# Hybrid SSM and sparse-attention block with gated convolutional feed-forward layer

A Trainium2 kernel in Tile, and a series of changes to it. Each change is traced through the code, then its result is given.

The kernel works through a list of weight steps: `nc.sync` loads a `raw` tile, ScalarE rounds it into an F32R `hi` tile, VectorE writes the remainder into a `lo` tile, and TensorE multiplies both with activations that are split in the same way. Trip `i` of the main loop issues loads up to step `i + LOADS`, from trip 3 on prepares steps up to `i + AHEAD`, and then turns to the matmuls of `steps[i]`, so four steps can hold weights at once and `SPLITS` is 4. Sums gather in one-bank PSUM tiles from `mm_bank` and `aux_bank`, and each group's `evac` moves them to SBUF. Smaller work such as attention, scans and transposes sits in generators on `aux`, which are advanced between steps. Tile derives the semaphores from the order in which the code touches each tile, and while `pin` is not empty the calls through `V`, `A` and `T` are kept in program order.

## The inputs

The reference program's inputs, by name, type and shape:

~~~text
x: float32 [1, 256, 2048]
mix_norm_w: float32 [1, 2048]
w_in: float32 [1, 2048, 10320]
ssm_conv_w: float32 [1, 4, 3072]
ssm_conv_b: float32 [1, 3072]
ssm_dt_bias: float32 [1, 32]
ssm_a_log: float32 [1, 32]
ssm_d: float32 [1, 32]
ssm_norm_w: float32 [1, 2048]
cmp_pos_k: float32 [1, 32, 128]
cmp_w1_k: float32 [1, 4096, 256]
cmp_w2_k: float32 [1, 256, 128]
cmp_pos_v: float32 [1, 32, 128]
cmp_w1_v: float32 [1, 4096, 256]
cmp_w2_v: float32 [1, 256, 128]
attn_norm_w: float32 [1, 2048]
w_out: float32 [1, 4096, 2048]
ffn_norm_w: float32 [1, 2048]
w_up: float32 [1, 2048, 11264]
ffn_conv_w: float32 [1, 3, 11264]
ffn_conv_b: float32 [1, 11264]
w_down: float32 [1, 5632, 2048]
final_norm_w: float32 [2048]
~~~

## The kernel

This version passes the check below. Parts that the changes do not touch are left out, as marked.

~~~python
import math
from collections import deque
from contextlib import ExitStack
import concourse.bass as bass
import concourse.tile as tile
from concourse import mybir
from concourse.masks import make_identity
from concourse._compat import with_exitstack
F32 = mybir.dt.float32
F32R = mybir.dt.float32r
AF = mybir.ActivationFunctionType
ALU = mybir.AluOpType
AX = mybir.AxisListType
P = 128
D = 2048
L = 256
NT = 2
DFF = 5632
NK = D // P
NH = 16
NG = 4
NCMP = 15
NHID = 256
NSH = 32
EPS = 1e-6
AHEAD, LOADS, WARM, FILL = 3, 7, 7, 4
RAWS, SPLITS, LATE = 4, 4, 4
R_SSM = 1.5
RATE = {"b": 2, "c": 2, "dt": 2, "x": 2, "ck": 1, "cv": 1, "q": 1.45, "z": 1.45}
PLAN = "b0 b1 c0 c1 x0 dt x1 x2 x3 x4 x5 x6 x7 kc0 kc1 vc0 vc1 ks0+ks1|ck vs kw0+kw1|cv vw " \
       "q0 q1 q2 q3 z0 z1 q4 q5 z2 z3 q6 q7 z4 z5 z6 z7"
NEG = -1e30
SCALE = 128 ** -0.5
C_Z, C_XS, C_B, C_C, C_DT, C_Q = 0, 2048, 4096, 4608, 5120, 5152
C_KC, C_VC, C_KS, C_VS, C_KW, C_VW, C_GL = 7200, 7712, 8224, 8736, 9248, 9760, 10272
@with_exitstack
def hymba_kernel(
    ctx: ExitStack,
    tc: tile.TileContext,
    x, mix_norm_w, w_in, ssm_conv_w, ssm_conv_b, ssm_dt_bias, ssm_a_log, ssm_d, ssm_norm_w,
    cmp_pos_k, cmp_w1_k, cmp_w2_k, cmp_pos_v, cmp_w1_v, cmp_w2_v, attn_norm_w, w_out,
    ffn_norm_w, w_up, ffn_conv_w, ffn_conv_b, w_down, final_norm_w, out,
):
    nc = tc.nc
    x, out = x[0], out[0]
    w_in, w_out, w_up, w_down = w_in[0], w_out[0], w_up[0], w_down[0]
    const = ctx.enter_context(tc.tile_pool(name="const", bufs=1))
    gp = ctx.enter_context(tc.tile_pool(name="gp", bufs=1))
    stage = ctx.enter_context(tc.tile_pool(name="stage", bufs=3))
    tmp = ctx.enter_context(tc.tile_pool(name="tmp", bufs=2))
    mmp = ctx.enter_context(tc.tile_pool(name="mmp", bufs=4, space=bass.MemoryType.PSUM))
    auxp = ctx.enter_context(tc.tile_pool(name="auxp", bufs=4, space=bass.MemoryType.PSUM))
    dram = ctx.enter_context(tc.tile_pool(name="dram", bufs=1, space=bass.MemoryType.DRAM))
    def big(slot, shape, dtype, name):
        return gp.tile(shape, dtype, tag=f"G{slot}", name=name)
    def wide(slot, shape, dtype, name):
        return gp.tile(shape, dtype, tag=f"H{slot}", name=name)
    def mm_bank():
        return mmp.tile([P, 512], F32, tag="mm", name="mm")
    def aux_bank():
        return auxp.tile([P, 512], F32, tag="aux", name="aux")
    def t256(tag, bufs=2):
        return tmp.tile([P, L], F32, tag=tag, name=tag, bufs=bufs)
    class Pinned:
        def __init__(self, eng):
            self.eng = eng
        def __getattr__(self, name):
            fn = getattr(self.eng, name)
            if not pin:
                return fn
            return lambda *a, **kw: tc.keep_in_program_order(fn(*a, **kw))
    pin = []
    V, A, T = Pinned(nc.vector), Pinned(nc.scalar), Pinned(nc.tensor)
    def split(hi, lo, src):
        A.activation(hi, src, AF.Copy)
        V.tensor_tensor(lo, src, hi.bitcast(F32), op=ALU.subtract)
    def split_scaled(hi, lo, src, col):
        A.activation(hi, src, AF.Copy, scale=col)
        V.scalar_tensor_tensor(lo, src, col, hi.bitcast(F32), op0=ALU.mult, op1=ALU.subtract)
    warm_t = big(33, [P, P], F32, "warm_t")
    V.memset(warm_t, 1.0)
    xin = []
    def load_xin(q):
        xt = big(16 + q, [P, NT, 512], F32, f"x_{q}")
        nc.sync.dma_start(xt, x.rearrange("(t p) c -> p t c", p=P)[:, :, q * 512:(q + 1) * 512])
        xin.append(xt)
    load_xin(0)
    mrow = big(20, [NK, P], F32, "mrow")
    A.dma_start(mrow, mix_norm_w[0].rearrange("(r c) -> r c", c=P))
    ident = const.tile([P, P], F32, name="ident")
    make_identity(nc, ident)
    sqrt_set = const.tile([P, 1], F32, name="sqrt_set")
    V.memset(sqrt_set, 1.0)
    eps_t = const.tile([P, 1], F32, name="eps_t")
    V.memset(eps_t, EPS)
    tri = const.tile([P, P], F32, name="tri")
    nc.gpsimd.memset(tri, 1.0)
    nc.gpsimd.affine_select(tri, tri, pattern=[[1, P]], compare_op=ALU.is_ge, fill=0.0, base=0, channel_multiplier=-1)
    t31 = const.tile([P, 1], F32, name="t31")
# ... lines 100 to 102 left out
    for t in range(NT):
        ns = t + 1
        d_ = const.tile([P, 16 + 256 * ns], F32, name=f"dm{t}")
# ... lines 106 to 113 left out
    ones = const.tile([P, 1], F32, name="ones")
    nc.gpsimd.memset(ones, 1.0)
    def load_sqrt(src):
        A.activation(sqrt_set, src, AF.Sqrt)
    load_sqrt(sqrt_set)
    def rsqrt_parts(ssq, n, name, more=None):
        v = const.tile([P, n], F32, name=f"{name}_v")
        r = const.tile([P, n], F32, name=f"{name}_r")
        q = const.tile([P, n], F32, name=f"{name}_q")
        A.activation(r, ssq, AF.Sqrt, bias=eps_t if more is None else more, scale=1.0 / D)
        V.tensor_scalar(v, ssq, 1.0 / D, EPS if more is None else more, op0=ALU.mult, op1=ALU.add)
        V.reciprocal(r, r)
        if n == 1:
            V.scalar_tensor_tensor(q, r, v, r, op0=ALU.mult, op1=ALU.mult)
        else:
            V.tensor_tensor(q, r, r, op=ALU.mult)
            V.tensor_tensor(q, q, v, op=ALU.mult)
        V.tensor_scalar(q, q, -0.5, 1.5, op0=ALU.mult, op1=ALU.add)
        return r, q
    def rsqrt_mean(ssq, n, name):
        r, q = rsqrt_parts(ssq, n, name)
        V.tensor_tensor(r, r, q, op=ALU.mult)
        return r
    hc = [wide(i, [P, 4, 2, L], F32R, f"hcat{i}") for i in range(4)]
    hcat = lambda k: hc[k // 4][:, k % 4]
    mixc = const.tile([P, NK], F32, name="mixc")
    def warm_up(n):
        warm = aux_bank()
        for i in range(n):
            T.matmul(warm[:, 0:P], warm_t, warm_t, start=True, stop=True)
    def mix_columns():
        ps = aux_bank()
        T.transpose(ps[:, 0:NK], mrow, ident[0:NK, 0:NK])
        V.tensor_copy(mixc, ps[:, 0:NK])
    xpart = const.tile([P, NT, 4], F32, name="xpart")
    r1, r1bc = [], []
    def square_x(qs):
        for q in qs:
            sq = big(30, [P, 512], F32, "xsqa")
            A.activation(sq, xin[q][:, 0], AF.Square, accum_out=xpart[:, 0, q:q + 1])
            x_ = xin[q][:, 1]
            sq = big(31, [P, 512], F32, "xsqv")
            V.scalar_tensor_tensor(sq, x_, 1.0, x_, op0=ALU.mult, op1=ALU.mult, accum_out=xpart[:, 1, q:q + 1])
    def root_x():
        tot = const.tile([P, NT], F32, name="xss")
        V.tensor_reduce(tot, xpart, axis=AX.X, op=ALU.add)
        r1.append(rsqrt_mean(tot, NT, "r1"))
    def spread_root():
        ps = aux_bank()
        for t in range(NT):
            T.matmul(ps[:, t * P:(t + 1) * P], r1[0][:, t:t + 1].to_broadcast([P, P]), ident, start=True, stop=True)
        r1bc.append(t256("gate", 2))
        V.tensor_copy(r1bc[0], ps[:, 0:256])
    def split_x(ks):
        for k in ks:
            ps = aux_bank()
            c = (k % 4) * P
            for t in range(NT):
                T.transpose(ps[:, t * P:(t + 1) * P], xin[k // 4][:, t, c:c + P], ident)
            split_scaled(hcat(k)[:, 0], hcat(k)[:, 1], ps[:, 0:256], mixc[:, k:k + 1])
    prm = const.tile([P, 584], F32, name="prm")
    O_CW, O_CB, O_SN, O_AN, O_FN, O_PK, O_PV, O_FW, O_FB = 0, 96, 120, 136, 152, 168, 200, 232, 496
    pcol = lambda i: prm[:, i:i + 1]
    dtb = const.tile([NSH, 1], F32, name="dtb")
    nA = const.tile([NSH, 1], F32, name="nA")
    drow = const.tile([P, NSH], F32, name="drow")
    dcol = const.tile([P, NK], F32, name="dcol")
# ... lines 181 to 221 left out
    def drain():
        while aux:
            tick(1)
    def exhaust(gen):
        for _ in gen:
            pass
    def capture(fn, *a, **kw):
        k = len(steps)
        fn(*a, **kw)
        sub = steps[k:]
        del steps[k:]
        return sub
    def interleave(a, b):
        for s_, t_ in zip(a, b):
            steps.extend((s_, t_))
    class Step:
        pass
    def add_chunk(pieces, nk, ncol, mm, post=None, ticks=2, pre=None):
        kh = nk // 2
        for hf in range(2):
            s = Step()
            def load(hf=hf, s=s):
                raw = stage.tile([P, 1024], F32, tag="raw", name="raw", bufs=RAWS)
                s.raw = raw[:, :kh * ncol].rearrange("p (k c) -> p k c", k=kh)
                for dst, src in pieces(s.raw, hf * kh, kh):
                    nc.sync.dma_start(dst, src)
            def prep_hi(s=s):
                hi = stage.tile([P, 1024], F32R, tag="hi", name="whi", bufs=SPLITS)
                hv = hi[:, :kh * ncol].rearrange("p (k c) -> p k c", k=kh)
                if s is steps[0]:
                    for i in (0, 2):
                        split_x(range(i, i + 2))
                        A.activation(hv[:, i:i + 2], s.raw[:, i:i + 2], AF.Copy)
                else:
                    A.activation(hv, s.raw, AF.Copy)
                s.w = [hv]
            def prep_lo(s=s):
                lo = stage.tile([P, 1024], F32R, tag="lo", name="wlo", bufs=SPLITS)
                lv = lo[:, :kh * ncol].rearrange("p (k c) -> p k c", k=kh)
                V.tensor_tensor(lv, s.raw, s.w[0].bitcast(F32), op=ALU.subtract)
                s.w.append(lv)
            s.load = load
            s.prep = prep_hi, prep_lo
            s.mm = lambda s=s, hf=hf: mm(hf, s.w)
            s.mm_pass = lambda p_, s=s, hf=hf: mm(hf, s.w, passes=(p_,))
            s.post = post if hf == 1 else None
            s.pre = pre if hf == 0 else None
            s.ticks = ticks
            steps.append(s)
    def chan_pair(src, k_of, evac, nk=NK, ticks=2, pre=None):
        st = {}
        for kk in range(0, nk, 8):
            def mm(hf, w, kk=kk, passes=(0, 1)):
                hv, lv = w
                if kk == 0 and hf == 0 and 0 in passes:
                    st["ps"] = [mm_bank(), mm_bank()]
                ks = [(kl, kk + hf * 4 + kl) for kl in range(4)]
                for kl, k in ks if 0 in passes else ():
                    for c in range(2):
                        T.matmul(st["ps"][c], hv[:, kl, c * P:(c + 1) * P], k_of(k), start=(k == 0), stop=False)
                for c in range(2) if 1 in passes else ():
                    for kl, k in ks:
                        T.matmul(st["ps"][c][:, 256:512], lv[:, kl, c * P:(c + 1) * P], k_of(k)[:, 0, :],
                                 start=False, stop=(k == nk - 1))
            def post():
                for c in range(2):
                    evac(c, st["ps"][c])
            add_chunk(lambda rv, k0, n, kk=kk: [(rv, src[(kk + k0) * P:(kk + k0 + n) * P, :].rearrange("(k p) c -> p k c", p=P))],
                      8, 256, mm, post if kk + 8 == nk else None, ticks, pre if kk == 0 else None)
    def join(ps, scale=None, out_=None):
        rt = t256("rt")
        u = t256("u") if out_ is None else out_
        if scale is None:
            A.activation(rt, ps[:, 256:512], AF.Copy)
            V.tensor_tensor(u, ps[:, 0:256], rt, op=ALU.add)
        else:
            A.activation(rt, ps[:, 256:512], AF.Copy, scale=scale)
            V.scalar_tensor_tensor(u, ps[:, 0:256], scale, rt, op0=ALU.mult, op1=ALU.add)
        return u
    def tok_group(src, nk, act, evac, ticks=2):
        st = {}
        for kk in range(0, nk, 4):
            def mm(hf, w, kk=kk, ts=range(NT)):
                hv, lv = w
                if kk == 0 and hf == 0:
                    st["ps"] = [mm_bank() for _ in range(NT)]
                ks = [(kl, kk + hf * 2 + kl) for kl in range(2)]
                for t in ts:
                    for kl, k in ks:
                        for hl in range(2):
                            T.matmul(st["ps"][t], act(k)[:, hl, t * P:(t + 1) * P], hv[:, kl],
                                     start=(k == 0 and hl == 0), stop=False)
                for t in ts:
                    for kl, k in ks:
                        T.matmul(st["ps"][t], act(k)[:, 0, t * P:(t + 1) * P], lv[:, kl],
                                 start=False, stop=(k == nk - 1))
            def post():
                for t in range(NT):
                    evac(t, st["ps"][t])
            add_chunk(lambda rv, k0, n, kk=kk: [(rv, src[(kk + k0) * P:(kk + k0 + n) * P, :].rearrange("(k p) c -> p k c", p=P))],
                      4, 512, mm, post if kk + 4 >= nk else None, ticks)
        return st
    tokp = const.tile([P, NT, 112], F32, name="tokp")
# ... lines 325 to 327 left out
    acum_d = dram.tile([NSH, L], F32, name="acum_d")
    def dt_softplus(t80):
        dw = big(31, [NSH, 4, L], F32, "dtw")
        xb, m, z2, p_ = (dw[:, i] for i in range(4))
        ow = big(32, [NSH, 2, L], F32, "dtw2")
        e, ones_r = ow[:, 0], ow[:, 1]
        V.memset(ones_r, 1.0)
        A.activation(xb, t80[0:32], AF.Identity, bias=dtb)
        V.tensor_scalar(m, xb, 0.0, None, op0=ALU.max)
        A.activation(e, xb, AF.Abs)
        yield
        A.activation(e, e, AF.Exp, scale=-1.0)
        tc.keep_in_program_order(nc.scalar.activation(nA, nA, AF.Exp))
        V.tensor_scalar(nA, nA, -1.0, None, op0=ALU.mult)
        V.tensor_scalar(z2, e, 2.0, None, op0=ALU.add)
        V.reciprocal(z2, z2)
        V.tensor_tensor(e, e, z2, op=ALU.mult)
        V.tensor_tensor(z2, e, e, op=ALU.mult)
        V.tensor_scalar(p_, z2, 1.0 / 17, None, op0=ALU.mult)
        yield
        for n in (15, 13, 11):
            V.scalar_tensor_tensor(p_, p_, 1.0 / n, z2, op0=ALU.add, op1=ALU.mult)
        yield
        for n in (9, 7, 5, 3):
            V.scalar_tensor_tensor(p_, p_, 1.0 / n, z2, op0=ALU.add, op1=ALU.mult)
        yield
        V.scalar_tensor_tensor(p_, p_, 1.0, e, op0=ALU.add, op1=ALU.mult)
        V.scalar_tensor_tensor(m, p_, 2.0, m, op0=ALU.mult, op1=ALU.add)
        V.tensor_scalar(xb, m, nA, None, op0=ALU.mult)
        V.tensor_tensor_scan(e, ones_r, xb, 0.0, op0=ALU.mult, op1=ALU.add)
        A.dma_start(acum_d, e)
        yield
        ps = aux_bank()
        for t in range(NT):
            b = t * 144
            sl = slice(t * P, (t + 1) * P)
            T.transpose(ps[:, b:b + 32], m[:, sl], ident[0:32, 0:32])
            T.transpose(ps[:, b + 32:b + 64], e[:, sl], ident[0:32, 0:32])
            T.transpose(ps[:, b + 64:b + 144], t80[0:80, sl], ident[0:80, 0:80])
        pv = ps[:, 0:288].rearrange("p (t c) -> p t c", t=2)
        V.tensor_copy(tokp[:, :, 0:64], pv[:, :, 0:64])
        A.activation(gates, pv[:, :, 96:144], AF.Exp, scale=-1.0)
        V.tensor_scalar(gates, gates, 1.0, None, op0=ALU.add)
        V.reciprocal(gates, gates)
        V.tensor_scalar(gates[:, 0, 0:16], gates[:, 0, 0:16], t31, None, op0=ALU.mult)
        yield
    dst = {}
    def dt_mm(hf, w):
        hv, lv = w
        if hf == 0:
            dst["ps"] = mm_bank()
        for kl in range(8):
            k = hf * 8 + kl
            T.matmul(dst["ps"][0:80], hv[:, kl], hcat(k), start=(k == 0), stop=False)
            T.matmul(dst["ps"][0:80, 256:512], lv[:, kl], hcat(k)[:, 0], start=False, stop=(k == NK - 1))
    def dt_post():
        ps = dst["ps"]
        rt, u = t256("rt"), big(33, [P, L], F32, "t80")
        A.activation(rt[0:80], ps[0:80, 256:512], AF.Copy)
        V.tensor_tensor(u[0:80], ps[0:80, 0:256], rt[0:80], op=ALU.add)
        V.tensor_tensor(u[0:80], u[0:80], r1bc[0][0:80], op=ALU.mult)
        aux.append(dt_softplus(u))
    def dt_job():
        add_chunk(lambda rv, k0, n: [(rv[:, :, 0:32], w_in[k0 * P:(k0 + n) * P, C_DT:C_DT + 32].rearrange("(k p) c -> p k c", p=P)),
                              (rv[:, :, 32:80], w_in[k0 * P:(k0 + n) * P, C_GL:C_GL + 48].rearrange("(k p) c -> p k c", p=P))],
                  16, 80, dt_mm, dt_post)
    def join_x(ps, scale=None, out_=None):
        u = join(ps, scale, out_)
        V.tensor_tensor(u, u, r1bc[0], op=ALU.mult)
        return u
    def conv_ssm(ps, i):
        u = join_x(ps)
        acc = t256("acc")
        A.activation(acc, u, AF.Identity, bias=pcol(O_CB + i), scale=pcol(O_CW + 72 + i))
        for j in range(1, 4):
            V.scalar_tensor_tensor(acc[:, j:], u[:, :L - j], pcol(O_CW + (3 - j) * 24 + i), acc[:, j:],
                                   op0=ALU.mult, op1=ALU.add)
        return acc
    bc = [big(12 + g, [P, 2, 2, L], F32R, f"bc{g}") for g in range(NG)]
    cbt = []
    def cb_group(g):
        if g % 2 == 0:
            cbt.append(big(29 + g // 2, [P, 2, 384], F32, f"cbt{g // 2}"))
        for st in range(2):
            ps = aux_bank()
            b_ = bc[g][:, 0, :, st * P:(st + 1) * P]
            T.matmul(ps, b_[:, 0], bc[g][:, 1], start=True, stop=False)
            T.matmul(ps[:, 256:512], b_[:, 1], bc[g][:, 1, 0], start=False, stop=True)
            rt = t256("rt")
            cv = cbt[g // 2][:, g % 2]
            n = L - st * P
            A.activation(rt[:, :n], ps[:, 256 + st * P:512], AF.Copy)
# ... lines 420 to 422 left out
    def bc_evac(which, g0):
        def evac(c, ps):
            g = g0 + c
            acc = conv_ssm(ps, 16 + which * 4 + g)
            A.activation(acc, acc, AF.Silu)
            split(bc[g][:, which, 0], bc[g][:, which, 1], acc)
            if which == 1:
                aux.append(cb_group(g))
        return evac
# ... lines 432 to 483 left out
        def evac(c, ps):
            i = pr * 2 + c
            acc = conv_ssm(ps, i)
            if i % 4 == 0:
                xs.append(big(8 + i // 4, [P, 4, L], F32, f"xs{i // 4}"))
            A.activation(xs[i // 4][:, i % 4], acc, AF.Silu)
            if i % 4 == 3:
                ssm_gens.append(make_xdt(i // 4))
                aux.append(ssm_gens[-1])
            if i == 15:
                ssm_gens.append(ssm_heads())
                aux.append(ssm_gens[-1])
# ... lines 496 to 500 left out
    def kc_evac(which, g0):
        def evac(c, ps):
            g = g0 + c
            if g == 0:
                kcv[which] = big(31 + which, [P, NG, L], F32, f"kcv{which}")
            join_x(ps, out_=kcv[which][:, g])
            if g == 3:
                kv_done.append(which)
                if which == 0 or 0 in cmp_done:
                    queue_blocks(which)
        return evac
    blk = [None] * 4
    def queue_blocks(which):
        blk_gen.append(blocks(which))
        aux.appendleft(blk_gen[which])
    def blocks(which):
        pos = O_PK if which == 0 else O_PV
        kv = kcv[which].rearrange("p g (m b) -> p b g m", b=16)
        for qd in range(4):
            bt = big(12 + qd, [P, 8, 2, 60], F32R, f"blk{which}{qd}")
            blk[qd] = bt
            bf = tmp.tile([P, 512], F32, tag="w512", name="blkf", bufs=1)[:, 0:480].rearrange("p (b r) -> p b r", b=8)
# ... lines 523 to 526 left out
            split(bt[:, :, 0], bt[:, :, 1], bf)
            yield
    def kx_evac(b, g0):
        def evac(c, ps):
            g = g0 + c
            if kcat[g] is None:
                kt = big(20 + g, [P, 2, 528], F32R, f"kcat{g}")
                V.memset(kt[:, :, 15:16].bitcast(F32), 0.0)
                kcat[g] = kt
            u = join_x(ps).rearrange("p (s k) -> p s k", s=2)
            dv_ = [kcat[g][:, hl, 16:528].rearrange("p (s b k) -> p s b k", s=2, b=2)[:, :, b] for hl in range(2)]
            split(dv_[0], dv_[1], u)
        return evac
    def cmp_job(which, w1, ticks):
        st = {}
        w1v = w1[0].rearrange("(o d) c -> d o c", d=P)
        for qd in range(4):
            def mm(hf, w, qd=qd):
                hv, lv = w
                if qd == 0 and hf == 0:
                    st["ps"] = aux_bank()
                for i in range(4):
                    pos = qd * 8 + hf * 4 + i
                    b_ = blk[qd][:, hf * 4 + i]
                    if pos == 0:
                        T.matmul(st["ps"][0:120, 0:256], b_, hv[:, i], start=True, stop=False)
                    T.matmul(st["ps"][0:60, 0:256], b_[:, 0], lv[:, i], start=False, stop=False)
                    if pos > 0:
                        T.matmul(st["ps"][0:120, 0:256], b_, hv[:, i], start=False, stop=(pos == 31))
            def post():
                aux.appendleft(cmp_tail(which, st["ps"]))
                cmp_done.append(which)
                if which == 0 and 1 in kv_done:
                    queue_blocks(1)
            add_chunk(lambda rv, k0, n, qd=qd: [(rv, w1v[:, qd * 8 + k0:qd * 8 + k0 + n, :])], 8, 256, mm,
                      post if qd == 3 else None, ticks, (lambda: exhaust(blk_gen[which])) if qd == 0 else None)
    def thrice(v):
        return v.unsqueeze(2).to_broadcast([P, v.shape[1], 3, NCMP])
    def places(v):
        return v.rearrange("p a (i k) -> p a i k", i=3)[:, :, :, 0:NCMP]
    def cmp_tail(which, ps1):
        w2 = tmp.tile([P, 2, P], F32, tag="w2", name="w2", bufs=1)
# ... lines 569 to 603 left out
        else:
# ... lines 605 to 608 left out
            vt = big(33, [P, 512], F32R, "vcmp")
            A.activation(vt[0:96], ps[0:96], AF.Copy)
            V.tensor_tensor(vt[64:96], ps[64:96], vt[64:96].bitcast(F32), op=ALU.subtract)
            vcmp.append(vt)
            yield
    def v_evac(b):
        def evac(t, ps):
            if b == 0 and t == 0:
                for g_ in ssm_gens:
                    exhaust(g_)
            vt = big(16 + 2 * b + t, [P, 2, 512], F32R, f"v{b}{t}")
            split_scaled(vt[:, 0], vt[:, 1], ps, r1[0][:, t:t + 1])
            vv[b, t] = vt
        return evac
    qp = {}
    scored = set()
    yat = [None] * NG
    asq = [None]
    def attention(g):
        q = [qp[2 * g], qp[2 * g + 1]]
        p0 = big(29, [P, 4, 272], F32, "p0")
        p1 = [big(27 + i, [P, 2, 528], F32, f"p1{i}") for i in range(2)]
        nm = [tmp.tile([P, 4, 3], F32, tag=f"nm{t}", name=f"nm{t}", bufs=1) for t in range(NT)]
        sm = [tmp.tile([P, 4, 3], F32, tag=f"sm{t}", name=f"sm{t}", bufs=1) for t in range(NT)]
        slope = [2.0 ** (-0.5 * (4 * g + h + 1)) for h in range(4)]
        def scores(t, h):
            qh = q[h // 2][:, h % 2, :, t * P:(t + 1) * P]
            dstp = p0[:, h] if t == 0 else p1[h // 2][:, h % 2]
            for lo_, n in ((0, 272), (272, 256))[:t + 1]:
                ps = aux_bank()
                kh, kl = kcat[g][:, 0, lo_:lo_ + n], kcat[g][:, 1, lo_:lo_ + n]
                T.matmul(ps[:, :n], qh[:, 0], kh, start=True, stop=False)
                T.matmul(ps[:, :n], qh[:, 0], kl, start=False, stop=False)
                T.matmul(ps[:, :n], qh[:, 1], kh, start=False, stop=True)
                V.scalar_tensor_tensor(dstp[:, lo_:lo_ + n], dm[t][:, lo_:lo_ + n], slope[h], ps[:, :n],
                                       op0=ALU.mult, op1=ALU.add)
        def stats(t, pt, hs):
            n = len(hs)
            o_ = nm[t][:, hs[0]:hs[0] + n]
            V.tensor_reduce(o_[:, :, 0], pt[:, :, 0:16], axis=AX.X, op=ALU.max, negate=True)
            if t == 0:
                V.tensor_reduce(o_[:, :, 1:3], pt[:, :, 16:272].rearrange("p h (b k) -> p h b k", b=2),
                                axis=AX.X, op=ALU.max, negate=True)
            else:
                for i in range(n):
# ... lines 654 to 681 left out
        def place_cmp(t):
            pc[t] = tmp.tile([P, 512], F32, tag="w512", name="pc", bufs=1)[:, 0:384].rearrange("p (h k) -> p h k", h=4)
# ... lines 684 to 715 left out
        def finish(po, t):
            pov = po.rearrange("p (h q) -> p h q", h=4)
            A.activation(yat[g][:, :, t * P:(t + 1) * P], pov, AF.Copy)
            sq = tmp.tile([P, 512], F32, tag="w512", name="asqt", bufs=1)
# ... lines 720 to 778 left out
        def evac(c, ps):
            if c == 0:
                if pr >= 3:
                    while (pr - 3) // 2 not in scored:
                        tick(1)
                qp[pr] = big(24 + pr % 3, [P, 2, 2, L], F32R, "qp")
            u = join_x(ps, scale=SCALE)
            split(qp[pr][:, c, 0], qp[pr][:, c, 1], u)
            if pr % 2 == 1 and c == 1:
                aux.append(attention(pr // 2))
# ... lines 789 to 791 left out
        def evac(c, ps):
            i = pr * 2 + c
            u = join_x(ps)
            s_ = t256("acc")
            A.activation(s_, u, AF.Silu)
            y = xs[i // 4][:, i % 4]
            V.tensor_tensor(y, y, s_, op=ALU.mult)
            if i == 0:
                ssq[0] = t256("bc1", 1)
                A.activation(ssq[0], y, AF.Square)
            else:
                A.activation(s_, y, AF.Square)
                V.tensor_tensor(ssq[0], ssq[0], s_, op=ALU.add)
# ... lines 805 to 834 left out
    def token_rsqrt(sq, name):
        ps = aux_bank()
        for t in range(NT):
            T.matmul(ps[:, t:t + 1], sq(t), ones[:, 0:1], start=True, stop=True)
        return rsqrt_mean(ps[:, 0:2], 2, name)
# ... lines 840 to 858 left out
    xsq = const.tile([P, NT, 4], F32, name="xsqs")
# ... lines 860 to 871 left out
    def wout_evac(c, part):
        def evac(t, ps):
            sl = x1[c][:, t]
            V.scalar_tensor_tensor(sl, ps, rr[part][:, t:t + 1], sl, op0=ALU.mult, op1=ALU.add)
            if part == "s":
                jk = tmp.tile([P, 512], F32, tag="w512", name="junk", bufs=1)
                A.activation(jk, sl, AF.Square, accum_out=xsq[:, t, c:c + 1])
                if t == 1:
                    aux.append(transpose_x1(c))
                    if c == 3:
                        drain()
                        aux.append(make_r2())
        return evac
    r2bc = [None]
    def make_r2():
        tot = const.tile([P, NT], F32, name="x1ss")
        V.tensor_reduce(tot, xsq, axis=AX.X, op=ALU.add)
        r2 = rsqrt_mean(tot, NT, "r2")
        yield
        ps = aux_bank()
        for t in range(NT):
            T.matmul(ps[:, t * P:(t + 1) * P], r2[:, t:t + 1].to_broadcast([P, P]), ident, start=True, stop=True)
        r2bc[0] = t256("bc1", 1)
        V.tensor_copy(r2bc[0], ps[:, 0:256])
        yield
    n_before = len(steps)
    for c in range(4):
        for part, r0_ in (("a", 0), ("s", D)):
            tok_group(w_out[r0_:r0_ + D, c * 512:(c + 1) * 512], NK,
                      (lambda k: ycat(k)) if part == "a" else (lambda k: ycat(16 + k)), wout_evac(c, part))
    def start_wout():
        drain()
        aux.append(split_attn())
        drain()
        aux.append(split_ssm())
    steps[n_before].pre = start_wout
    def load_x(c):
        def f():
            x1[c] = big(12 + c, [P, NT, 512], F32, f"x1_{c}")
            for t in range(NT):
                nc.sync.dma_start(x1[c][:, t], x[t * P:(t + 1) * P, c * 512:(c + 1) * 512])
        return f
    for c in range(4):
        steps[n_before + 16 * c + 1].pre = load_x(c)
    steps[n_before + 7].drain_after = True
    acts = [None] * 22
    act_slots = [8, 9, 10, 11] + list(range(16, 34))
    acat = lambda k: acts[k // 2][:, k % 2]
    gl_ = {}
    def conv_ffn(ps, i, out_):
        u = join(ps)
        V.tensor_tensor(u, u, r2bc[0], op=ALU.mult)
        A.activation(out_, u, AF.Identity, bias=pcol(O_FB + i), scale=pcol(O_FW + 176 + i))
        for j in range(1, 3):
            V.scalar_tensor_tensor(out_[:, j:], u[:, :L - j], pcol(O_FW + (2 - j) * 88 + i), out_[:, j:],
                                   op0=ALU.mult, op1=ALU.add)
    def gate_evac(pr):
        def evac(c, ps):
            if c == 0:
                drain()
            g_ = t256("gate", 2)
            conv_ffn(ps, pr * 2 + c, g_)
            A.activation(g_, g_, AF.Silu)
            gl_[c] = g_
        return evac
    def val_evac(pr):
        def evac(c, ps):
            k = pr * 2 + c
            acc = t256("acc")
            conv_ffn(ps, 44 + k, acc)
            V.tensor_tensor(acc, acc, gl_[c], op=ALU.mult)
            if c == 0:
                acts[pr] = big(act_slots[pr], [P, 2, 2, L], F32R, f"act{pr}")
            split(acat(k)[:, 0], acat(k)[:, 1], acc)
        return evac
    for pr in range(22):
        chan_pair(w_up[:, pr * 256:(pr + 1) * 256], hcat2, gate_evac(pr))
        chan_pair(w_up[:, DFF + pr * 256:DFF + (pr + 1) * 256], hcat2, val_evac(pr))
    fsq = const.tile([P, NT, 4], F32, name="fsq")
    fnw = []
    tqs = []
    def load_fnw():
        ft = wide(0, [P, 4, 512], F32, "fnw")
        nc.sync.dma_start(ft.rearrange("p c e -> p (c e)"), final_norm_w.partition_broadcast(P))
        fnw.append(ft)
    def prod_steps(src, np_, pr, act, banks, first, last):
        for kl in range(2):
            k = 2 * pr + kl
            def mm(hf, w, k=k, kl=kl, ids=((0, 0), (0, 1), (1, 0), (1, 1))):
                hv, lv = w
                x_ = banks["x"]
                if not x_:
                    x_.extend(banks["xb"]() for _ in range(4))
                for t, n in ids:
                    for hl in range(2):
                        T.matmul(x_[2 * t + n], act(k)[:, hl, t * P:(t + 1) * P], hv[:, n],
                                 start=(first and kl == 0 and hl == 0), stop=False)
                for t, n in ids:
                    T.matmul(x_[2 * t + n], act(k)[:, 0, t * P:(t + 1) * P], lv[:, n],
                             start=False, stop=(last and kl == 1))
            s = Step()
            def load(k=k, s=s):
                raw = stage.tile([P, 1024], F32, tag="raw", name="raw", bufs=RAWS)
                s.raw = raw.rearrange("p (n c) -> p n c", n=2)
                nc.sync.dma_start(raw, src[k * P:(k + 1) * P, np_ * 1024:(np_ + 1) * 1024])
            s.load = load
            s.prep = halves(s, lambda s=s: s.raw)
            s.mm = lambda s=s, mm=mm: mm(0, s.w)
            s.mm_ids = lambda ids, s=s, mm=mm: mm(0, s.w, ids=ids)
            s.k = k
            s.post = s.pre = None
            s.ticks = 2 - (np_ == 0 and k < 36)
            steps.append(s)
    def halves(s, src, n=2):
        def prep_hi():
            hi = stage.tile([P, 1024], F32R, tag="hi", name="whi", bufs=SPLITS)
            hv = hi.rearrange("p (n c) -> p n c", n=2)
            A.activation(hv[:, 0:n], src()[:, 0:n], AF.Copy)
            s.w = [hv]
        def prep_lo():
            lo = stage.tile([P, 1024], F32R, tag="lo", name="wlo", bufs=SPLITS)
            lv = lo.rearrange("p (n c) -> p n c", n=2)
            V.tensor_tensor(lv[:, 0:n], src()[:, 0:n], s.w[0].bitcast(F32)[:, 0:n], op=ALU.subtract)
            s.w.append(lv)
        return prep_hi, prep_lo
    def seven_steps(src, np_, pr, parts, banks, first, last):
        st = {}
        def product(bank, a_, w, n, x_first=False):
            (hv, lv), (ah, al) = w, a_()
            kw = dict(start=False, stop=False)
            T.matmul(bank, ah, hv[:, n], start=x_first, stop=False)
            T.matmul(bank, al, hv[:, n], **kw)
            T.matmul(bank, ah, lv[:, n], start=False, stop=last and any(bank is b for b in banks["y"]))
        def y(i):
            if not banks["y"]:
                banks["y"].extend(banks["yb"]() for _ in range(4))
            return banks["y"][i]
        def mm_a(s):
            product(y(0), lambda: parts["a11"], s.w, 0, first)
            product(y(1), lambda: parts["s1"], s.w, 1, first)
        def mm_b(s):
            product(banks["x"][0], lambda: parts["a12"], s.w, 0)
            product(banks["x"][1], lambda: parts["s4"], s.w, 1)
        def mm_c(s):
            product(y(2), lambda: parts["s2"], s.w, 0, first)
            product(y(3), lambda: parts["s3"], s.w, 1, first)
        def mm_d(s):
            product(banks["x"][2], lambda: parts["a22"], s.w, 0)
        def load_row(kl):
            def load():
                raw = stage.tile([P, 1024], F32, tag="raw", name="raw", bufs=RAWS)
                st[kl] = raw.rearrange("p (n c) -> p n c", n=2)
                k = 2 * pr + kl
                nc.sync.dma_start(raw, src[k * P:(k + 1) * P, np_ * 1024:(np_ + 1) * 1024])
            return load
        def t1():
            V.tensor_tensor(st[0][:, 1], st[0][:, 1], st[0][:, 0], op=ALU.subtract)
        def t23():
            q_ = tqs[0][:, 0]
            st["q"] = q_
            V.tensor_tensor(q_[:, 0], st[1][:, 1], st[0][:, 1], op=ALU.subtract)
            V.tensor_tensor(q_[:, 1], q_[:, 0], st[0][:, 0], op=ALU.subtract)
        def t4():
            q_ = tqs[0][:, 1]
            st["r"] = q_
            V.tensor_tensor(q_[:, 0], st[1][:, 0], st["q"][:, 0], op=ALU.subtract)
        def ready():
            while "a22" not in parts:
                tick(1)
# ... lines 1041 to 1051 left out
    def sums(pr, places_, parts):
        at = acts[pr]
        a_ = tmp.tile([P, 512], F32, tag="w512", name="arow", bufs=1).rearrange("p (k t) -> p k t", k=2)
# ... lines 1055 to 1078 left out
    SEVEN = list(range(7))
    N_SEVEN = 6, 7
    parts = [{} for _ in SEVEN]
    spots = []
    def make_spots():
# ... lines 1084 to 1086 left out
        ones_ = [tmp.tile([P, 2, P], F32R, tag=tag, name=f"sums_{tag}", bufs=2)
                 for tag in ("rt", "u", "acc", "gate") for _ in range(2)]
        ones_.append(tmp.tile([P, 2, P], F32R, tag="bc1", name="sums_bc1", bufs=1))
        spots.extend(ones_[3 * j:3 * j + 3] for j in range(3))
    def gather(i0, i1):
        if i0 == 0:
            make_spots()
        for i in range(i0, i1):
            yield from sums(SEVEN[i], lambda i=i: spots[i], parts[i])
    def start_down():
        drain()
        tq = wide(1, [P, 2, 2, 512], F32, "tq")
        tqs.append(tq)
        aux.append(gather(0, N_SEVEN[1]))
# ... lines 1101 to 1118 left out
    def square(t, c, src, col, n=512):
        jk = tmp.tile([P, 512], F32, tag="w512", name="junk", bufs=1)
        A.activation(jk[:, 0:n], src, AF.Square, accum_out=col)
    def down_evac(c):
        def evac(t, ps):
            sl = x1[c][:, t]
            V.tensor_tensor(sl, ps, sl, op=ALU.add)
            square(t, c, sl, fsq[:, t, c:c + 1])
        return evac
    def weigh():
        for c in range(2):
            for t in range(NT):
                yield
                V.tensor_tensor(x1[c][:, t], x1[c][:, t], fnw[0][:, c], op=ALU.mult)
        yield
    fpart = const.tile([P, NT], F32, name="fpart")
    fhalf = const.tile([P, 2], F32, name="fhalf")
    def partial_sums(t):
        V.tensor_reduce(fpart[:, t:t + 1], fsq[:, t, 0:3], axis=AX.X, op=ALU.add)
        V.tensor_scalar(fpart[:, t:t + 1], fpart[:, t:t + 1], 1.0 / D, EPS, op0=ALU.mult, op1=ALU.add)
    def finish_tokens(t, ssq_, more):
        v, p_, f = (const.tile([P, 1], F32, name=f"fin{n_}{t}") for n_ in "vpf")
        r_ = const.tile([P, 1], F32, name=f"finr{t}")
        A.activation(r_, ssq_, AF.Sqrt, bias=more, scale=1.0 / D)
        V.tensor_scalar(v, ssq_, 1.0 / D, more, op0=ALU.mult, op1=ALU.add)
        V.reciprocal(r_, r_)
        V.scalar_tensor_tensor(p_, r_, v, r_, op0=ALU.mult, op1=ALU.mult)
        V.scalar_tensor_tensor(f, p_, -3.0, r_, op0=ALU.add, op1=ALU.mult)
        for q, (c, c0, n) in enumerate(((2, 0, 256), (0, 0, 512), (2, 256, 256), (1, 0, 512), (3, 0, 512))):
            o_ = x1[c][:, t, c0:c0 + n]
            if c < 2:
                A.activation(o_, o_, AF.Copy, scale=f)
            else:
                V.scalar_tensor_tensor(o_, o_, f, fnw[0][:, c, c0:c0 + n], op0=ALU.mult, op1=ALU.mult)
            nc.sync.dma_start(out[t * P:(t + 1) * P, c * 512 + c0:c * 512 + c0 + n], o_)
    orders = ["ppp" + "spp" * 5 + "sppp", "pp" + "sp" + "spp" * 4 + "sp" + "sppp"]
    down = []
    n_down = len(steps)
    for np_, order in enumerate(orders):
        banks = {"x": [], "y": [], "xb": aux_bank if np_ == 0 else mm_bank, "yb": mm_bank if np_ == 0 else aux_bank}
        down.append(banks)
        ns = N_SEVEN[np_]
        left = {"p": list(range(ns, 22)), "s": list(range(ns))}
        assert order.count("s") == ns and order.count("p") == 22 - ns
        for i, o in enumerate(order):
            j = left[o].pop(0)
            if o == "p":
                prod_steps(w_down, np_, j, acat, banks, i == 0, i == len(order) - 1)
            else:
                seven_steps(w_down, np_, SEVEN[j], parts[j], banks, j == 0, j == ns - 1)
                if j == ns - 1:
                    steps[-1].post = lambda np_=np_, banks=banks: aux.append(merge(np_, banks))
        if np_ == 0:
            def post0(banks=banks):
                drain()
                for t in range(NT):
                    for n_ in range(2):
                        down_evac(n_)(t, banks["x"][2 * t + n_])
# ... lines 1177 to 1186 left out
    def half_of(s_, ps, cols, fresh):
        hv, lv = s_.w
        for hl in range(2):
            T.matmul(ps, acat(s_.k)[:, hl, P:2 * P], hv[:, 1, cols], start=(fresh and hl == 0 and s_ is last[0]), stop=False)
        T.matmul(ps, acat(s_.k)[:, 0, P:2 * P], lv[:, 1, cols], start=False, stop=s_ is last[-1])
    def last_mm():
# ... lines 1193 to 1204 left out
        partial_sums(1)
        more_ = down[1]["y"][0]
        sl = x1[3][:, 1]
        for s_ in last:
            half_of(s_, x_[3][:, 0:256], slice(0, 256), False)
        V.tensor_tensor(sl, x_[3], sl, op=ALU.add)
        square(1, 3, sl[:, 0:256], fhalf[:, 0:1], 256)
        more1 = const.tile([P, 1], F32, name="more1")
        V.scalar_tensor_tensor(more1, fhalf[:, 0:1], 1.0 / D, fpart[:, 1:2], op0=ALU.mult, op1=ALU.add)
        for s_ in last:
            half_of(s_, more_[:, 0:256], slice(256, 512), True)
        V.tensor_tensor(sl[:, 256:512], more_[:, 0:256], sl[:, 256:512], op=ALU.add)
        square(1, 3, sl[:, 256:512], fhalf[:, 1:2], 256)
        finish_tokens(1, fhalf[:, 1:2], more1)
    last[-1].mm = last_mm
    n = len(steps)
    li = pi = 0
    def loads_to(i):
        nonlocal li
        while li < n and li <= i:
            if steps[li].load:
                steps[li].load()
            li += 1
# ... lines 1228 to 1232 left out
    load_params()
    pin.append(1)
    warm_up(WARM)
    mix_columns()
    square_x((0,))
    steps[0].prep[0]()
    warm_up(FILL)
    steps[0].prep[1]()
    pi = 1
    steps[6].post, steps[3].post = steps[3].post, None
    credit = 0.0
    for i in range(n):
        loads_to(i + LOADS)
        while pi < n and pi <= i + AHEAD and i > 2:
            for f_ in steps[pi].prep:
                f_()
            pi += 1
        s = steps[i]
        if s.pre:
            s.pre()
        if i < 3:
            s.mm_pass(0)
            steps[pi].prep[0]()
            split_x(range(4 * i + 4, 4 * i + 8))
            steps[pi].prep[1]()
            pi += 1
            s.mm_pass(1)
            if i == 1:
# ... lines 1261 to 1280 left out
_INS = ['x', 'mix_norm_w', 'w_in', 'ssm_conv_w', 'ssm_conv_b', 'ssm_dt_bias', 'ssm_a_log', 'ssm_d', 'ssm_norm_w',
        'cmp_pos_k', 'cmp_w1_k', 'cmp_w2_k', 'cmp_pos_v', 'cmp_w1_v', 'cmp_w2_v', 'attn_norm_w', 'w_out',
        'ffn_norm_w', 'w_up', 'ffn_conv_w', 'ffn_conv_b', 'w_down', 'final_norm_w']
_OUTS = [((1, 256, 2048), 'float32')]
def kernel(**inputs):
# ... lines 1286 to 1292 left out
    for name in _INS:
        a = _np.ascontiguousarray(inputs[name])
        arrays[f"in_{name}_dram"] = a
        args.append(nc.dram_tensor(f"in_{name}_dram", a.shape, _mybir.dt.from_np(a.dtype), kind="ExternalInput").ap())
    for i, (shape, dtype) in enumerate(_OUTS):
        dt = _mybir.dt.from_np(_np.dtype(dtype))
        args.append(nc.dram_tensor(f"out_{i}_dram", shape, dt, kind="ExternalOutput").ap())
# ... lines 1300 to 1305 left out
~~~

## The check

Each version is built for the chip and then run in the instruction-level simulator with its race detector on. The run must end, and the outputs must be finite and agree with the reference within bounds. A version can fail by a data race (a PSUM bank conflict among them), a semaphore race, a deadlock, NaN or inf, wrong values, a read of memory that it has not written, or a refusal by the build. The simulator fills memory that was never written with NaN and refuses most reads of bytes that still belong to an earlier tile. Tile gives a tile its slot at its first write; tiles of one tag take their slots in the order in which the code first writes them, while other ready work may be reordered; a deadlock over slots is found when the kernel is built.

## Change 1, to the kernel above

~~~diff
--- before.py
+++ after.py
@@ -48,6 +48,7 @@
     gp = ctx.enter_context(tc.tile_pool(name="gp", bufs=1))
     stage = ctx.enter_context(tc.tile_pool(name="stage", bufs=3))
     tmp = ctx.enter_context(tc.tile_pool(name="tmp", bufs=2))
+    low = ctx.enter_context(tc.tile_pool(name="low", bufs=1))
     mmp = ctx.enter_context(tc.tile_pool(name="mmp", bufs=4, space=bass.MemoryType.PSUM))
     auxp = ctx.enter_context(tc.tile_pool(name="auxp", bufs=4, space=bass.MemoryType.PSUM))
     dram = ctx.enter_context(tc.tile_pool(name="dram", bufs=1, space=bass.MemoryType.DRAM))
@@ -134,7 +135,11 @@
         r, q = rsqrt_parts(ssq, n, name)
         V.tensor_tensor(r, r, q, op=ALU.mult)
         return r
+    gp.tile([P, 16], F32, tag="pad", name="gpad")
     hc = [wide(i, [P, 4, 2, L], F32R, f"hcat{i}") for i in range(4)]
+    small = lambda tag: gp.tile([P, 4, 3], F32, tag=tag, name=tag)
+    for tag in ("nm1", "sm0", "sm1"):
+        small(tag)
     hcat = lambda k: hc[k // 4][:, k % 4]
     mixc = const.tile([P, NK], F32, name="mixc")
     def warm_up(n):
@@ -146,6 +151,7 @@
         T.transpose(ps[:, 0:NK], mrow, ident[0:NK, 0:NK])
         V.tensor_copy(mixc, ps[:, 0:NK])
     xpart = const.tile([P, NT, 4], F32, name="xpart")
+    const.tile([P, 8], F32, name="pad")
     r1, r1bc = [], []
     def square_x(qs):
         for q in qs:
@@ -236,6 +242,18 @@
             steps.extend((s_, t_))
     class Step:
         pass
+    lo_all = low.tile([P, SPLITS * 1024 + 32], F32R, tag="lo", name="wlo")
+    edge = {}
+    def lo_buf(s):
+        c = s.at % SPLITS * 1024 + s.shift
+        return lo_all[:, c:c + 1024]
+    def place_all():
+        down = lambda i: -(-i // SPLITS) * SPLITS
+        out, down_ = down(edge["out"]), down(edge["down"])
+        for i, s in enumerate(steps):
+            s.at = i
+            s.shift = 0 if out <= i < edge["up"] or i >= down_ else 32
+            s.late = edge["up"] <= i < edge["up"] + SPLITS
     def add_chunk(pieces, nk, ncol, mm, post=None, ticks=2, pre=None):
         kh = nk // 2
         for hf in range(2):
@@ -256,7 +274,7 @@
                     A.activation(hv, s.raw, AF.Copy)
                 s.w = [hv]
             def prep_lo(s=s):
-                lo = stage.tile([P, 1024], F32R, tag="lo", name="wlo", bufs=SPLITS)
+                lo = lo_buf(s)
                 lv = lo[:, :kh * ncol].rearrange("p (k c) -> p k c", k=kh)
                 V.tensor_tensor(lv, s.raw, s.w[0].bitcast(F32), op=ALU.subtract)
                 s.w.append(lv)
@@ -530,7 +548,7 @@
         def evac(c, ps):
             g = g0 + c
             if kcat[g] is None:
-                kt = big(20 + g, [P, 2, 528], F32R, f"kcat{g}")
+                kt = big(20 + g, [P, 2, 544], F32R, f"kcat{g}")
                 V.memset(kt[:, :, 15:16].bitcast(F32), 0.0)
                 kcat[g] = kt
             u = join_x(ps).rearrange("p (s k) -> p s k", s=2)
@@ -627,9 +645,9 @@
     def attention(g):
         q = [qp[2 * g], qp[2 * g + 1]]
         p0 = big(29, [P, 4, 272], F32, "p0")
-        p1 = [big(27 + i, [P, 2, 528], F32, f"p1{i}") for i in range(2)]
-        nm = [tmp.tile([P, 4, 3], F32, tag=f"nm{t}", name=f"nm{t}", bufs=1) for t in range(NT)]
-        sm = [tmp.tile([P, 4, 3], F32, tag=f"sm{t}", name=f"sm{t}", bufs=1) for t in range(NT)]
+        p1 = [big(27 + i, [P, 2, 544], F32, f"p1{i}") for i in range(2)]
+        nm = [low.tile([P, 4, 3], F32, tag="nm0", name="nm0"), small("nm1")]
+        sm = [small("sm0"), small("sm1")]
         slope = [2.0 ** (-0.5 * (4 * g + h + 1)) for h in range(4)]
         def scores(t, h):
             qh = q[h // 2][:, h % 2, :, t * P:(t + 1) * P]
@@ -894,7 +912,7 @@
         r2bc[0] = t256("bc1", 1)
         V.tensor_copy(r2bc[0], ps[:, 0:256])
         yield
-    n_before = len(steps)
+    n_before = edge["out"] = len(steps)
     for c in range(4):
         for part, r0_ in (("a", 0), ("s", D)):
             tok_group(w_out[r0_:r0_ + D, c * 512:(c + 1) * 512], NK,
@@ -944,6 +962,7 @@
                 acts[pr] = big(act_slots[pr], [P, 2, 2, L], F32R, f"act{pr}")
             split(acat(k)[:, 0], acat(k)[:, 1], acc)
         return evac
+    edge["up"] = len(steps)
     for pr in range(22):
         chan_pair(w_up[:, pr * 256:(pr + 1) * 256], hcat2, gate_evac(pr))
         chan_pair(w_up[:, DFF + pr * 256:DFF + (pr + 1) * 256], hcat2, val_evac(pr))
@@ -989,7 +1008,7 @@
             A.activation(hv[:, 0:n], src()[:, 0:n], AF.Copy)
             s.w = [hv]
         def prep_lo():
-            lo = stage.tile([P, 1024], F32R, tag="lo", name="wlo", bufs=SPLITS)
+            lo = lo_buf(s)
             lv = lo.rearrange("p (n c) -> p n c", n=2)
             V.tensor_tensor(lv[:, 0:n], src()[:, 0:n], s.w[0].bitcast(F32)[:, 0:n], op=ALU.subtract)
             s.w.append(lv)
@@ -1153,7 +1172,7 @@
             nc.sync.dma_start(out[t * P:(t + 1) * P, c * 512 + c0:c * 512 + c0 + n], o_)
     orders = ["ppp" + "spp" * 5 + "sppp", "pp" + "sp" + "spp" * 4 + "sp" + "sppp"]
     down = []
-    n_down = len(steps)
+    n_down = edge["down"] = len(steps)
     for np_, order in enumerate(orders):
         banks = {"x": [], "y": [], "xb": aux_bank if np_ == 0 else mm_bank, "yb": mm_bank if np_ == 0 else aux_bank}
         down.append(banks)
@@ -1218,6 +1237,7 @@
         finish_tokens(1, fhalf[:, 1:2], more1)
     last[-1].mm = last_mm
     n = len(steps)
+    place_all()
     li = pi = 0
     def loads_to(i):
         nonlocal li
@@ -1244,6 +1264,8 @@
     for i in range(n):
         loads_to(i + LOADS)
         while pi < n and pi <= i + AHEAD and i > 2:
+            if steps[pi].late and pi > i + AHEAD - 1:
+                break
             for f_ in steps[pi].prep:
                 f_()
             pi += 1
~~~

The change replaces the four rotating `lo` tiles with slices of one tile, `lo_all`, offset by 0 or 32 columns per step, and moves or widens several attention tiles. Two things are to be checked: whether no `lo_buf(s)` write, where `s.shift` changes, covers columns that a matmul issued later still needs from an earlier step, and whether every column read of the 544-wide `kcat` and `p1` was written.

`lo_buf` starts a step at `s.at % SPLITS * 1024 + s.shift`, up to 1024 columns. From trip 3 on, trip i prepares steps up to i + 3 before step i's matmuls. The shift falls from 32 to 0 only at `out` and `down_`, both multiples of 4, hence at slot 0: columns 0 to 1023, while pending slots 1 to 3 start at 1056, 2080 and 3104. Each following write starts where the new slice below it ends and stops short of the old slice above.

The shift rises at `edge["up"]`. A write there reaches 32 columns into the next slot, held by the step three earlier. `late` and `pi > i + AHEAD - 1` delay these preps one trip, so that step's matmuls are issued first and Tile makes the write wait for them. Slot 3 ends at 4128, the width of `lo_all`. No pending column is covered.

`scores` reads `kcat` at (0, 272) and (272, 256), columns 0 to 527. The memset fills 15 and `split` fills `16:528`; lower columns keep their indices. For t = 1 the same two ranges are written into `p1`. The added columns 528 to 543 are outside these accesses.

Verdict: it passes the check.

Result: the version passed the check.

## Change 2, to the kernel above

~~~diff
--- before.py
+++ after.py
@@ -236,6 +236,8 @@
             steps.extend((s_, t_))
     class Step:
         pass
+    def lo_buf():
+        return stage.tile([P, 1024], F32R, tag="lo", name="wlo", bufs=SPLITS)
     def add_chunk(pieces, nk, ncol, mm, post=None, ticks=2, pre=None):
         kh = nk // 2
         for hf in range(2):
@@ -256,7 +258,7 @@
                     A.activation(hv, s.raw, AF.Copy)
                 s.w = [hv]
             def prep_lo(s=s):
-                lo = stage.tile([P, 1024], F32R, tag="lo", name="wlo", bufs=SPLITS)
+                lo = lo_buf()
                 lv = lo[:, :kh * ncol].rearrange("p (k c) -> p k c", k=kh)
                 V.tensor_tensor(lv, s.raw, s.w[0].bitcast(F32), op=ALU.subtract)
                 s.w.append(lv)
@@ -274,29 +276,28 @@
             def mm(hf, w, kk=kk, passes=(0, 1)):
                 hv, lv = w
                 if kk == 0 and hf == 0 and 0 in passes:
-                    st["ps"] = [mm_bank(), mm_bank()]
+                    st["ps"] = [mm_bank()[:, 0:L] for _ in range(2)]
                 ks = [(kl, kk + hf * 4 + kl) for kl in range(4)]
                 for kl, k in ks if 0 in passes else ():
                     for c in range(2):
-                        T.matmul(st["ps"][c], hv[:, kl, c * P:(c + 1) * P], k_of(k), start=(k == 0), stop=False)
+                        for hl in range(2):
+                            T.matmul(st["ps"][c], hv[:, kl, c * P:(c + 1) * P], k_of(k)[:, hl],
+                                     start=(k == 0 and hl == 0), stop=False)
                 for c in range(2) if 1 in passes else ():
                     for kl, k in ks:
-                        T.matmul(st["ps"][c][:, 256:512], lv[:, kl, c * P:(c + 1) * P], k_of(k)[:, 0, :],
+                        T.matmul(st["ps"][c], lv[:, kl, c * P:(c + 1) * P], k_of(k)[:, 0],
                                  start=False, stop=(k == nk - 1))
             def post():
                 for c in range(2):
                     evac(c, st["ps"][c])
             add_chunk(lambda rv, k0, n, kk=kk: [(rv, src[(kk + k0) * P:(kk + k0 + n) * P, :].rearrange("(k p) c -> p k c", p=P))],
                       8, 256, mm, post if kk + 8 == nk else None, ticks, pre if kk == 0 else None)
-    def join(ps, scale=None, out_=None):
-        rt = t256("rt")
+    def rooted(ps, root, scale=None, out_=None):
         u = t256("u") if out_ is None else out_
         if scale is None:
-            A.activation(rt, ps[:, 256:512], AF.Copy)
-            V.tensor_tensor(u, ps[:, 0:256], rt, op=ALU.add)
+            V.tensor_tensor(u, ps, root, op=ALU.mult)
         else:
-            A.activation(rt, ps[:, 256:512], AF.Copy, scale=scale)
-            V.scalar_tensor_tensor(u, ps[:, 0:256], scale, rt, op0=ALU.mult, op1=ALU.add)
+            V.scalar_tensor_tensor(u, ps, scale, root, op0=ALU.mult, op1=ALU.mult)
         return u
     def tok_group(src, nk, act, evac, ticks=2):
         st = {}
@@ -375,26 +376,23 @@
     def dt_mm(hf, w):
         hv, lv = w
         if hf == 0:
-            dst["ps"] = mm_bank()
+            dst["ps"] = mm_bank()[0:80, 0:L]
         for kl in range(8):
             k = hf * 8 + kl
-            T.matmul(dst["ps"][0:80], hv[:, kl], hcat(k), start=(k == 0), stop=False)
-            T.matmul(dst["ps"][0:80, 256:512], lv[:, kl], hcat(k)[:, 0], start=False, stop=(k == NK - 1))
+            for hl in range(2):
+                T.matmul(dst["ps"], hv[:, kl], hcat(k)[:, hl], start=(k == 0 and hl == 0), stop=False)
+            T.matmul(dst["ps"], lv[:, kl], hcat(k)[:, 0], start=False, stop=(k == NK - 1))
     def dt_post():
         ps = dst["ps"]
-        rt, u = t256("rt"), big(33, [P, L], F32, "t80")
-        A.activation(rt[0:80], ps[0:80, 256:512], AF.Copy)
-        V.tensor_tensor(u[0:80], ps[0:80, 0:256], rt[0:80], op=ALU.add)
-        V.tensor_tensor(u[0:80], u[0:80], r1bc[0][0:80], op=ALU.mult)
+        u = big(33, [P, L], F32, "t80")
+        V.tensor_tensor(u[0:80], ps, r1bc[0][0:80], op=ALU.mult)
         aux.append(dt_softplus(u))
     def dt_job():
         add_chunk(lambda rv, k0, n: [(rv[:, :, 0:32], w_in[k0 * P:(k0 + n) * P, C_DT:C_DT + 32].rearrange("(k p) c -> p k c", p=P)),
                               (rv[:, :, 32:80], w_in[k0 * P:(k0 + n) * P, C_GL:C_GL + 48].rearrange("(k p) c -> p k c", p=P))],
                   16, 80, dt_mm, dt_post)
     def join_x(ps, scale=None, out_=None):
-        u = join(ps, scale, out_)
-        V.tensor_tensor(u, u, r1bc[0], op=ALU.mult)
-        return u
+        return rooted(ps, r1bc[0], scale, out_)
     def conv_ssm(ps, i):
         u = join_x(ps)
         acc = t256("acc")
@@ -919,8 +917,7 @@
     acat = lambda k: acts[k // 2][:, k % 2]
     gl_ = {}
     def conv_ffn(ps, i, out_):
-        u = join(ps)
-        V.tensor_tensor(u, u, r2bc[0], op=ALU.mult)
+        u = rooted(ps, r2bc[0])
         A.activation(out_, u, AF.Identity, bias=pcol(O_FB + i), scale=pcol(O_FW + 176 + i))
         for j in range(1, 3):
             V.scalar_tensor_tensor(out_[:, j:], u[:, :L - j], pcol(O_FW + (2 - j) * 88 + i), out_[:, j:],
@@ -989,7 +986,7 @@
             A.activation(hv[:, 0:n], src()[:, 0:n], AF.Copy)
             s.w = [hv]
         def prep_lo():
-            lo = stage.tile([P, 1024], F32R, tag="lo", name="wlo", bufs=SPLITS)
+            lo = lo_buf()
             lv = lo.rearrange("p (n c) -> p n c", n=2)
             V.tensor_tensor(lv[:, 0:n], src()[:, 0:n], s.w[0].bitcast(F32)[:, 0:n], op=ALU.subtract)
             s.w.append(lv)
~~~

The change sums all three split products in one 256-column PSUM region in `chan_pair` and `dt_mm`, and replaces `join` with one multiply by the root in `rooted`. Two things are to be checked: whether each region gets `start=True` on exactly its first matmul and then all three products, and whether every reader of these banks expects one finished 256-column sum with the root applied once.

In `chan_pair` k is `kk + hf * 4 + kl`, which takes each of 0 to 15 once, so `start=(k == 0 and hl == 0)` is true for one matmul per bank. Pass 0 issues `hv` with both halves of `k_of(k)`, and pass 1 issues `lv` with half 0: 48 matmuls per region, the last with k = 15. `dt_mm` has k = `hf * 8 + kl` and the same three products, also 48. Each region lies in its own `mm_bank()` tile of 512 fp32, one bank. The Trainium skill's PSUM page says that the flagged matmul clears the bank's written bits and later ones add where a bit is set. Every region therefore holds hi·hi, hi·lo and lo·hi.

The printed evacs of `chan_pair` reach the bank through `join_x` or `conv_ffn`. Both call `rooted`, which reads all 256 columns and multiplies by `r1bc[0]` or `r2bc[0]` once; with `SCALE` the two factors share one instruction. `dt_post` multiplies rows 0 to 79 by `r1bc[0][0:80]` once. Each instruction has one PSUM input. `tok_group` keeps its 512-column banks, so its readers `v_evac` and `wout_evac` still match.

Verdict: it passes the check.

Result: the version passed the check.

## Change 3, to the kernel above

~~~diff
--- before.py
+++ after.py
@@ -48,6 +48,7 @@
     gp = ctx.enter_context(tc.tile_pool(name="gp", bufs=1))
     stage = ctx.enter_context(tc.tile_pool(name="stage", bufs=3))
     tmp = ctx.enter_context(tc.tile_pool(name="tmp", bufs=2))
+    low = ctx.enter_context(tc.tile_pool(name="low", bufs=1))
     mmp = ctx.enter_context(tc.tile_pool(name="mmp", bufs=4, space=bass.MemoryType.PSUM))
     auxp = ctx.enter_context(tc.tile_pool(name="auxp", bufs=4, space=bass.MemoryType.PSUM))
     dram = ctx.enter_context(tc.tile_pool(name="dram", bufs=1, space=bass.MemoryType.DRAM))
@@ -134,7 +135,11 @@
         r, q = rsqrt_parts(ssq, n, name)
         V.tensor_tensor(r, r, q, op=ALU.mult)
         return r
+    gp.tile([P, 16], F32, tag="pad", name="gpad")
     hc = [wide(i, [P, 4, 2, L], F32R, f"hcat{i}") for i in range(4)]
+    small = lambda tag: gp.tile([P, 4, 3], F32, tag=tag, name=tag)
+    for tag in ("nm1", "sm0", "sm1"):
+        small(tag)
     hcat = lambda k: hc[k // 4][:, k % 4]
     mixc = const.tile([P, NK], F32, name="mixc")
     def warm_up(n):
@@ -236,6 +241,17 @@
             steps.extend((s_, t_))
     class Step:
         pass
+    hi_all = stage.tile([P, SPLITS * 1024 + 64], F32R, tag="hi", name="whi", bufs=1)
+    lo_all = stage.tile([P, SPLITS * 1024 + 64], F32R, tag="lo", name="wlo", bufs=1)
+    turn = {"hi": 0, "lo": 0, "chan": 0}
+    def split_buf(key, shift=0):
+        b = (hi_all if key == "hi" else lo_all)
+        j = turn[key] % SPLITS
+        turn[key] += 1
+        return b[:, j * 1024 + shift:(j + 1) * 1024 + shift]
+    def shifts(g):
+        g = max(g - 57, 0) // 4
+        return 8 * (g // 8 % 8), 8 * (g % 8)
     def add_chunk(pieces, nk, ncol, mm, post=None, ticks=2, pre=None):
         kh = nk // 2
         for hf in range(2):
@@ -246,7 +262,9 @@
                 for dst, src in pieces(s.raw, hf * kh, kh):
                     nc.sync.dma_start(dst, src)
             def prep_hi(s=s):
-                hi = stage.tile([P, 1024], F32R, tag="hi", name="whi", bufs=SPLITS)
+                s.shift = shifts(turn["chan"]) if ncol == 256 else (0, 0)
+                turn["chan"] += ncol == 256
+                hi = split_buf("hi", s.shift[0])
                 hv = hi[:, :kh * ncol].rearrange("p (k c) -> p k c", k=kh)
                 if s is steps[0]:
                     for i in (0, 2):
@@ -256,7 +274,7 @@
                     A.activation(hv, s.raw, AF.Copy)
                 s.w = [hv]
             def prep_lo(s=s):
-                lo = stage.tile([P, 1024], F32R, tag="lo", name="wlo", bufs=SPLITS)
+                lo = split_buf("lo", s.shift[1])
                 lv = lo[:, :kh * ncol].rearrange("p (k c) -> p k c", k=kh)
                 V.tensor_tensor(lv, s.raw, s.w[0].bitcast(F32), op=ALU.subtract)
                 s.w.append(lv)
@@ -984,12 +1002,12 @@
             steps.append(s)
     def halves(s, src, n=2):
         def prep_hi():
-            hi = stage.tile([P, 1024], F32R, tag="hi", name="whi", bufs=SPLITS)
+            hi = split_buf("hi")
             hv = hi.rearrange("p (n c) -> p n c", n=2)
             A.activation(hv[:, 0:n], src()[:, 0:n], AF.Copy)
             s.w = [hv]
         def prep_lo():
-            lo = stage.tile([P, 1024], F32R, tag="lo", name="wlo", bufs=SPLITS)
+            lo = split_buf("lo")
             lv = lo.rearrange("p (n c) -> p n c", n=2)
             V.tensor_tensor(lv[:, 0:n], src()[:, 0:n], s.w[0].bitcast(F32)[:, 0:n], op=ALU.subtract)
             s.w.append(lv)
~~~

The change takes the `hi` and `lo` buffers as column slices of `hi_all` and `lo_all`, offset by `shifts` for 256-column chunks, and adds the `low` pool and padding tiles. Two things are to be checked: whether a prep issued `AHEAD` steps early leaves intact every neighbouring-slot column that pending matmuls read when the shift changes, and whether the never-written `gpad` and `small` tiles hold up no other tile.

`split_buf` gives step s the slot `turn[key] % SPLITS`, columns from slot × 1024 + shift. `shifts` raises the `hi` offset by 8 every 32 counts of `turn["chan"]` until it returns to 0, and the `w_up` loop alone takes 22 × 2 × 4 = 176 counts, so several raises fall inside it.

Take a raise from h to h + 8 first used by step p. Step p + m, for m = 0, 1, 2, is prepared in trip p + m - 3, ahead of that trip's matmuls. The slot above it belongs to step p + m - 3, still at offset h. In slot 0 the write covers h + 8 to h + 1031, while slot 1 begins at 1024 + h: eight columns are overwritten. Only slot 3 has nothing above it, so at least two of the three writes strike.

The `gpad` and `small` tiles have tags of their own and are never written, so they take no slot and hold nothing up. The damaged columns are `kl` 0, channels 0 to 7, of `hv`. Tile orders the accesses as issued, so the matmul multiplies another step's weights into `up` sums.

Verdict: it gives wrong values.

Result: the version gave wrong values.

~~~text
output 0 (1, 256, 2048): relative error 1.106e-01 (under 2e-2 is asked for); farthest at (0, 62, 1538): 1.5147711038589478 for 3.72133731842041
~~~

## Change 4, to the kernel above

~~~diff
--- before.py
+++ after.py
@@ -48,6 +48,7 @@
     gp = ctx.enter_context(tc.tile_pool(name="gp", bufs=1))
     stage = ctx.enter_context(tc.tile_pool(name="stage", bufs=3))
     tmp = ctx.enter_context(tc.tile_pool(name="tmp", bufs=2))
+    low = ctx.enter_context(tc.tile_pool(name="low", bufs=1))
     mmp = ctx.enter_context(tc.tile_pool(name="mmp", bufs=4, space=bass.MemoryType.PSUM))
     auxp = ctx.enter_context(tc.tile_pool(name="auxp", bufs=4, space=bass.MemoryType.PSUM))
     dram = ctx.enter_context(tc.tile_pool(name="dram", bufs=1, space=bass.MemoryType.DRAM))
@@ -236,6 +237,17 @@
             steps.extend((s_, t_))
     class Step:
         pass
+    hi_all = stage.tile([P, SPLITS * 1024 + 64], F32R, tag="hi", name="whi", bufs=1)
+    lo_all = stage.tile([P, SPLITS * 1024 + 64], F32R, tag="lo", name="wlo", bufs=1)
+    turn = {"hi": 0, "lo": 0, "chan": 0}
+    def split_buf(key, shift=0):
+        b = (hi_all if key == "hi" else lo_all)
+        j = turn[key] % SPLITS
+        turn[key] += 1
+        return b[:, j * 1024 + shift:(j + 1) * 1024 + shift]
+    def shifts(g):
+        g = max(g - 57, 0) // 4
+        return 8 * (g // 8 % 8), 8 * (g % 8)
     def add_chunk(pieces, nk, ncol, mm, post=None, ticks=2, pre=None):
         kh = nk // 2
         for hf in range(2):
@@ -246,7 +258,9 @@
                 for dst, src in pieces(s.raw, hf * kh, kh):
                     nc.sync.dma_start(dst, src)
             def prep_hi(s=s):
-                hi = stage.tile([P, 1024], F32R, tag="hi", name="whi", bufs=SPLITS)
+                s.shift = shifts(turn["chan"]) if ncol == 256 else (0, 0)
+                turn["chan"] += ncol == 256
+                hi = split_buf("hi", s.shift[0])
                 hv = hi[:, :kh * ncol].rearrange("p (k c) -> p k c", k=kh)
                 if s is steps[0]:
                     for i in (0, 2):
@@ -256,7 +270,7 @@
                     A.activation(hv, s.raw, AF.Copy)
                 s.w = [hv]
             def prep_lo(s=s):
-                lo = stage.tile([P, 1024], F32R, tag="lo", name="wlo", bufs=SPLITS)
+                lo = split_buf("lo", s.shift[1])
                 lv = lo[:, :kh * ncol].rearrange("p (k c) -> p k c", k=kh)
                 V.tensor_tensor(lv, s.raw, s.w[0].bitcast(F32), op=ALU.subtract)
                 s.w.append(lv)
@@ -984,12 +998,12 @@
             steps.append(s)
     def halves(s, src, n=2):
         def prep_hi():
-            hi = stage.tile([P, 1024], F32R, tag="hi", name="whi", bufs=SPLITS)
+            hi = split_buf("hi")
             hv = hi.rearrange("p (n c) -> p n c", n=2)
             A.activation(hv[:, 0:n], src()[:, 0:n], AF.Copy)
             s.w = [hv]
         def prep_lo():
-            lo = stage.tile([P, 1024], F32R, tag="lo", name="wlo", bufs=SPLITS)
+            lo = split_buf("lo")
             lv = lo.rearrange("p (n c) -> p n c", n=2)
             V.tensor_tensor(lv[:, 0:n], src()[:, 0:n], s.w[0].bitcast(F32)[:, 0:n], op=ALU.subtract)
             s.w.append(lv)
~~~

The change replaces the rotating `hi` and `lo` tiles with slices of `hi_all` and `lo_all`, chosen by `turn` and offset by `shifts` for 256-column chunks. Two things are to be checked: whether slices of all steps prepared but not yet multiplied are disjoint when their shifts differ, and whether `turn["hi"]` and `turn["lo"]` reuse a slot only after its previous step's matmuls are issued.

A 256-column step writes 1024 columns at slot × 1024 plus its shift, both in `hi_all` and in `lo_all`. The `hi` shift is `8 * (g // 8 % 8)`, where g grows by one per four counts, so it rises by 8 every 32 counts until it wraps to 0. The `w_up` pairs make 176 consecutive counts and contain such rises.

Let step p be the first with h + 8. With `AHEAD` 3, step p is written in trip p - 3, before the matmuls of step p - 3, which sits in the next slot at offset h. Steps p + 1 and p + 2 meet p - 2 and p - 1 in the same way. From slot j the write ends at (j + 1) × 1024 + h + 8, and the neighbour starts at (j + 1) × 1024 + h. Eight columns are shared unless j is 3, which is true for at most one of the three.

`turn["hi"]` and `turn["lo"]` each advance once per step, so a slot returns after four steps, when its old owner's matmuls are issued; that place holds. At the first, pending matmuls take eight foreign columns of rounded weights for `kl` 0, corrupting whole products and not just remainders.

Verdict: it gives wrong values.

Result: the version gave wrong values.

~~~text
output 0 (1, 256, 2048): relative error 1.106e-01 (under 2e-2 is asked for); farthest at (0, 62, 1538): 1.5147711038589478 for 3.721328020095825
~~~
